# A change to a kernel

A Trainium2 kernel in raw Bass. Each change is traced through the code before it is run; then its result is given, and at the end why.

## The inputs

From the reference program:

~~~python
D_MODEL = 1024
BATCH = 1
SEQ = 512
DEPTH = 1
ATTN_W = D_MODEL // 2
N_ATTN_HEADS = 8
HEAD_DIM = ATTN_W // N_ATTN_HEADS
POOL_W = D_MODEL - ATTN_W
POOL_WINDOWS = (2, 4, 8, 16)
POOL_C = POOL_W // len(POOL_WINDOWS)
IN_COLS = 3 * ATTN_W + N_ATTN_HEADS + POOL_W
D_FF = 2816
CONV_W = 3
Q_BLOCK = 128
EPS = 1e-6
GRID_W = 64
WIN_H_MAX = 8
WIN_W = 16
ATTN_HEADS = 8
ATTN_HEAD_DIM = 64
ATTN_WIDTH = ATTN_HEADS * ATTN_HEAD_DIM
DN_HEADS = 4
DN_HEAD_DIM = 128
DN_WIDTH = DN_HEADS * DN_HEAD_DIM
DN_CONV = 5
DN_CHUNK = 64
D_MIX = ATTN_WIDTH + DN_WIDTH
IN_COLS_2 = 3 * ATTN_WIDTH + 4 * DN_WIDTH + 4 * DN_HEADS
N_GROUPS = 8
EXPERTS_PER_GROUP = 8
N_EXPERTS = N_GROUPS * EXPERTS_PER_GROUP
TOP_K_IN_GROUP = 2
D_EXPERT = D_MODEL // 4
MOE_BLOCK = 256
_drawn_inputs = setup_inputs
def setup_inputs(seed=0):
    out = dict(first_inputs(seed))
    for name, value in second_inputs(seed + 1).items():
        if name != "x":
            out[name + "_2"] = value
    return out
def setup_inputs(seed=0):
    import zlib
    import numpy as np
    out = dict(_drawn_inputs(seed))
    spreads = {}
    factors = {'norm1_g': 4.707,
     'norm2_g': 4.164,
     'ffn_conv_b': 2.978,
     'ln1_g_2': 3.853,
     'attn_q_norm_g_2': 4.893,
     'attn_k_norm_g_2': 5.811,
     'attn_out_norm_g_2': 19.995,
     'dn_out_norm_g_2': 5.848,
     'ln2_g_2': 3.363,
     'router_group_b_2': 5.992,
     'router_expert_b_2': 14.339,
     'attn_rpb_2': 3.208}
    for name, (base, spread) in spreads.items():
        noise = np.random.default_rng([zlib.crc32(name.encode()), seed]).standard_normal(out[name].shape)
        drawn = base * np.exp(spread * noise) if base else spread * noise
        out[name] = __import__('jax').numpy.asarray(drawn.astype(out[name].dtype))
    for name, factor in factors.items():
        out[name] = (out[name] * factor).astype(out[name].dtype)
    return out
~~~

## The kernel

This version passes the check below. Parts that the changes do not touch are left out, as marked.

~~~python
from contextlib import ExitStack
import numpy as np
import concourse.bass as bass
from concourse import mybir
ALU = mybir.AluOpType
ACT = mybir.ActivationFunctionType
AXIS_X = mybir.AxisListType.X
F32 = mybir.dt.float32
F32R = mybir.dt.float32r
U32 = mybir.dt.uint32
P = 128
D = 1024
DC = D // P
T = 512
TT = T // P
HEADS = 8
DH = 64
# ... lines 18 to 23 left out
ROWS = T // GRID
# ... lines 25 to 35 left out
PICKS = TOP_K * T
PICK_TILES = PICKS // P
MORE = T // CAP - 1
# ... lines 39 to 48 left out
for _name, _rows in (("mod_b", 48), ("c", DC), ("norm1_g", DC), ("norm2_g", DC), ("final_g", DC),
# ... lines 50 to 62 left out
def constants():
# ... lines 64 to 67 left out
    out = {
        "ident": (i == j).astype(f),
        "ones": np.ones((P, P), f),
# ... lines 71 to 103 left out
class Queues:
    ENGINES = ("tensor", "vector", "scalar", "gpsimd", "sync")
# ... lines 106 to 110 left out
    def wait(self, engine, marks):
        for mark in marks:
            if mark is None:
                continue
            if isinstance(mark, list):
# ... lines 116 to 121 left out
    def do(self, engine, after, instruction, signal=True):
        self.wait(engine, after)
        if not signal:
# ... lines 125 to 130 left out
    def last(self, engine):
        return (self.done[engine], self.count[engine]) if self.count[engine] else None
    def stage(self):
        marks = [self.last(e) for e in ("tensor", "vector", "scalar", "gpsimd")]
        for e in ("tensor", "vector", "scalar", "gpsimd"):
            self.wait(e, marks)
        return marks
    def guard(self, value):
        self.before = {e: dict(w) for e, w in self.waited.items()}
# ... lines 140 to 145 left out
    def end_guard(self, nc, ctx, marks):
        marks = marks + [self.last(e) for e in self.ENGINES[:4]]
        for name in self.ENGINES[:4]:
            self.wait(name, marks)
# ... lines 150 to 162 left out
class Buffer:
    def __init__(self, ap):
        self.ap, self.free, self.busy = ap, [], False
    def release(self, *marks):
        self.free, self.busy = list(marks), False
class Split:
    def __init__(self, hi, lo):
# ... lines 170 to 175 stand in the diff
    def take(self):
        for _ in self.buffers:
            b = self.buffers[self.next]
            self.next = (self.next + 1) % len(self.buffers)
            if not b.busy:
                b.busy = True
                return b
        raise ValueError("no buffer is free")
class Lane:
# ... lines 185 to 196 left out
class Kernel:
    def __init__(self, nc, ctx, dram):
# ... lines 199 to 207 left out
        self.xT = sbuf("residual_T", DC * T)
        self.ring = sbuf("weight_ring", SLABS * SLAB)
        self.WORK = 30900
        with nc.sbuf_tensor("work", [P, self.WORK], F32) as self.work:
            pass
        self.roundeds = {}
        self.work_at = self.small_at = 0
        banks = [ctx.enter_context(nc.psum_tensor(f"bank{i}", [P, 512], F32)) for i in range(8)]
        self.banks = Rotation([b[:, :] for b in banks])
        self.slabs = Rotation([self.ring[:, i * SLAB:(i + 1) * SLAB] for i in range(SLABS)])
# ... lines 218 to 222 left out
    def area(self, *shape):
        n = int(np.prod(shape))
        ap = self.work[:, self.work_at:self.work_at + n]
        self.work_at += n
        assert self.work_at <= self.WORK, self.work_at
        return self.shaped(ap, shape)
    def rounded(self, n):
        at = self.work_at
        self.work_at += n
        assert self.work_at <= self.WORK, self.work_at
# ... lines 233 to 238 left out
    def area_split(self, chunks, n=T):
        halves = []
        for _ in range(2):
            halves.append(self.shaped(self.rounded(chunks * n), (chunks, n)))
        return Split([halves[0][:, k, :] for k in range(chunks)], [halves[1][:, k, :] for k in range(chunks)])
    def split_buffers(self, n):
        self.split_room = Rotation([(self.rounded(n), self.rounded(n)) for _ in range(3)])
    @staticmethod
    def shaped(ap, shape):
        if len(shape) == 2:
            return ap.rearrange("p (a b) -> p a b", a=shape[0])
        if len(shape) == 3:
            return ap.rearrange("p (a b c) -> p a b c", a=shape[0], b=shape[1])
        return ap
    def tiny(self, *shape):
# ... lines 254 to 257 left out
        return self.shaped(ap, shape)
    def c(self, name, rows=P):
        at, n = CONST[name]
        return self.const[0:rows, at:at + n]
    def v(self, name, i=0, n=1):
        at = VEC[name][0] + i
        return self.vec[:, at:at + n]
# ... lines 265 to 267 left out
    def mm(self, after, out, lhsT, rhs, start, stop, signal=None):
        signal = stop if signal is None else signal
        return self.q.do("tensor", after, lambda e: e.matmul(out, lhsT, rhs, start=start, stop=stop), signal)
    def turn(self, after, out, in_, signal=True):
        ident = self.c("ident")[0:in_.shape[0], 0:in_.shape[0]]
        return self.q.do("tensor", after, lambda e: e.transpose(out, in_, ident), signal)
    def act(self, after, out, in_, func, bias=0.0, scale=1.0, accum=None):
        more = {} if accum is None else {"accum_out": accum}
        if func == ACT.Copy:
            return self.q.do("scalar", after, lambda e: e.activation(out, in_, func, scale=scale, **more))
        return self.q.do("scalar", after,
                         lambda e: e.activation(out, in_, func, bias=bias, scale=scale, **more))
    def tt(self, after, out, a, b, op, engine="vector"):
        return self.q.do(engine, after, lambda e: e.tensor_tensor(out, a, b, op))
    def ts(self, after, out, a, s1, op0, s2=None, op1=None, engine="vector"):
# ... lines 283 to 288 left out
    def reduce(self, after, out, in_, op, negate=False):
        return self.q.do("vector", after, lambda e: e.tensor_reduce(out, in_, AXIS_X, op, negate=negate))
    def copy(self, after, out, in_, engine=None):
# ... lines 292 to 297 left out
    def recip(self, after, out, in_):
        return self.q.do("vector", after, lambda e: e.reciprocal(out, in_))
    def slab(self, *parts):
        i = self.slabs.next
        b = self.slabs.take()
        for at, shape, source in parts:
            n = int(np.prod(shape))
            mark = self.slab_lanes[i].copy("sync", b.free, self.shaped(b.ap[:, at:at + n], shape), source)
        b.landed = mark
        return b
    def columns(self, weight, first, n=512):
        b = self.slab((0, (DC, n), weight.rearrange("(k p) n -> p k n", p=P)[:, :, first:first + n]))
        b.view = self.shaped(b.ap[:, 0:DC * n], (DC, n))
        return b
    def split_weights(self, view, landed):
# ... lines 313 to 315 left out
        hi, lo = (self.shaped(ap[:, 0:n], shape) for ap in b.ap)
        m1 = self.act([landed, b.free], hi, view, ACT.Copy)
        m2 = self.tt([m1], lo, view, hi.bitcast(F32), ALU.subtract)
        b.hi, b.lo, b.ready = hi, lo, m2
        return b
    def stream(self, pieces):
        ahead = 2
        splits = {}
        for n in range(len(pieces) + ahead):
            if n < len(pieces):
                slab, view, last = pieces[n][0:3]
                slab = slab()
                splits[n] = self.split_weights(view(slab), slab.landed)
                if last:
                    slab.release(splits[n].ready)
# ... lines 331 to 337 left out
    def three_products(self, after, out, lhs, rhs, first, last, signal=None):
        self.mm(after, out, lhs[0], rhs[0], first, False)
        self.mm([], out, lhs[0], rhs[1], False, False)
        return self.mm([], out, lhs[1], rhs[0], False, last, last if signal is None else signal)
# ... lines 342 to 345 left out
                kept.append(load())
            return kept[0]
        return get
    def column_pieces(self, weight, first, src, after, finish, count=4):
        slab = self.once(lambda: self.columns(weight, first, count * P))
        out = []
        for j in range(count):
# ... lines 353 to 359 stand in the diff
            out.append((slab, lambda s, j=j: s.view[:, :, j * P:(j + 1) * P], j == count - 1, use,
                        lambda m, j=j: finish(j, self.bank_of_piece, m)))
        return out
    def row_pieces(self, weight, first, src, after, finish):
        slab = self.once(lambda: self.columns(weight, first))
        banks = []
        out = []
        for c in range(DC // 2):
            def use(b, c=c):
                if c == 0:
                    banks.extend(self.banks.take() for _ in range(TT))
                for i in range(TT):
# ... lines 372 to 378 stand in the diff
                return m
            def then(m):
                for i in range(TT):
                    finish(i, banks[i], m)
            out.append((slab, lambda s, c=c: s.view[:, 2 * c:2 * c + 2, :], c == DC // 2 - 1, use,
                        then if c == DC // 2 - 1 else None))
        return out
    def split_result(self, hi, lo, bank, mark, scale=1.0, free=()):
        m = self.act([mark, list(free)], hi, bank.ap, ACT.Copy, scale=scale)
        m = self.stt([m], lo, bank.ap, scale, hi.bitcast(F32), ALU.mult, ALU.subtract)
        bank.release(m)
        return m
    def load_small(self):
        lane = self.lane("small_in")
        d = self.dram
        lane.copy("scalar", [], self.const[:, :], d["constants"])
        stage = self.work[:, 0:VEC_TILES * P].rearrange("p (a b) -> p a b", b=P)
        lane.copy("scalar", [], stage, d["channel_vectors"].rearrange("(a p) n -> p a n", p=P))
        self.small_in = lane.copy("scalar", [], self.row[:, :],
                                  d["row_vectors"].to_broadcast([P, ROW_W]))
        bank = self.banks.take()
        for a in range(VEC_TILES):
            m = self.turn([self.small_in], bank.ap[:, a * P:(a + 1) * P], stage[:, a, :])
        self.vec_done = self.copy([m, self.small_in], self.vec[:, :], bank.ap[:, 0:VEC_TILES * P], "vector")
        bank.release(self.vec_done)
    def load_x(self):
        self.work_at = 4096
        lane = self.lane("x_in")
        x = self.area(TT, D)
        landed = lane.copy("scalar", [], x, self.dram["x"].rearrange("(i p) d -> p i d", p=P))
        xT = self.shaped(self.xT[:, :], (DC, T))
        marks = []
        for k in range(DC):
            bank = self.banks.take()
            for i in range(TT):
                m = self.turn([landed, self.small_in, bank.free], bank.ap[:, i * P:(i + 1) * P],
                              x[:, i, k * P:(k + 1) * P], signal=i == TT - 1)
# ... lines 416 to 422 stand in the diff
        self.mod = self.tiny(48)
    def modulation(self, part, first, last):
        acc = self.mod_acc
        for s in range(first, last):
            w = self.slab((0, (2, MOD_W), self.dram["mod_w"].rearrange("(k p) n -> p k n", p=P)[
                :, 2 * s:2 * s + 2, part * MOD_W:(part + 1) * MOD_W]))
            view = self.shaped(w.ap, (2, MOD_W))
            for k in range(2):
                col = self.c_act[:, 2 * s + k:2 * s + k + 1]
                if s + k == 0:
                    m = self.ts([w.landed, self.c_done, self.mod_free], acc, view[:, 0, :], col, ALU.mult)
                else:
                    m = self.stt([w.landed, m if s + k > first else self.mod_last], acc, view[:, k, :], col, acc,
# ... lines 436 to 438 left out
    def modulation_sum(self, part):
        for g in range(4):
            bank = self.banks.take()
            for j in range(4):
                at = (4 * g + j) * P
                m = self.mm([self.mod_last, bank.free], bank.ap[:, j * P:(j + 1) * P], self.mod_acc[:, at:at + P],
                            self.c("ones"), True, True)
            col = part * 16 + g * 4
            done = self.tt([m, self.vec_done], self.mod[:, col:col + 4], bank.ap[:, 0:512:P],
                           self.v("mod_b", col, 4), ALU.add)
            bank.release(done)
        self.mod_free = m
        return done
    def narrow(self, after, weight, landed, n, src, tmp):
        bank = self.banks.take()
# ... lines 454 to 483 stand in the diff
                                      self.rms_tmp[:, 3, :], ALU.mult, ALU.mult))
                continue
            y = squares.take()
            m = self.stt([inv, after, y.free], y.ap, self.xT3[:, k, :], gain[:, k:k + 1], self.rms_tmp[:, 3, :],
                         ALU.mult, ALU.mult)
            if shift is None:
                m = self.copy([m], out.hi[k], y.ap, "scalar")
                m = self.tt([m], out.lo[k], y.ap, out.hi[k].bitcast(F32), ALU.subtract)
            else:
                m = self.act([m], out.hi[k], y.ap, ACT.Identity, bias=shift[:, k:k + 1])
                m = self.stt([m], out.lo[k], y.ap, shift[:, k:k + 1], out.hi[k].bitcast(F32), ALU.add, ALU.subtract)
# ... lines 495 to 500 stand in the diff
    def attend(self, qT, kT, v, width, logits, out_row, ready, outs):
        n_buf = 3
        probs = Rotation([self.area(T) for _ in range(n_buf)])
        turned = Rotation([self.area(T) for _ in range(n_buf)])
        neg_max = self.tiny(TT, HEADS)
        total = self.tiny(TT, HEADS)
        inverse = self.tiny(TT, HEADS)
        state = {}
        def scores(i, h):
# ... lines 510 to 512 left out
            m = self.mm([bank.free, ready], bank.ap[:, 0:w], qT[rows, h // 2, i * P:(i + 1) * P],
# ... lines 514 to 520 left out
        def transposed(i, h):
# ... lines 522 to 525 left out
            for j in range(w // P):
                mark = self.turn([m, bank.free], bank.ap[:, j * P:(j + 1) * P], p.ap[:, j * P:(j + 1) * P],
                                 signal=j == w // P - 1)
# ... lines 529 to 532 left out
        def values(i, h):
# ... lines 534 to 537 left out
            for j in range(width(i) // P):
                for half in range(2):
                    m = self.mm([mark, ready, o.free], o.ap[half * DH:(half + 1) * DH, h * DH:(h + 1) * DH],
# ... lines 541 to 543 left out
            if h == HEADS - 1:
                inv = self.recip([exp], inverse[:, i, :], total[:, i, :])
                b = outs.take()
                o3 = o.ap.rearrange("p (h d) -> p h d", h=HEADS)
                m = self.tt([m, inv, b.free], b.ap.rearrange("p (h d) -> p h d", h=HEADS), o3,
# ... lines 549 to 559 left out
    def turn_row(self, b, mark, mixed, first, i):
        bank = self.banks.take()
        for j in range(4):
            m = self.turn([mark, bank.free], bank.ap[:, j * P:(j + 1) * P], b.ap[:, j * P:(j + 1) * P], signal=j == 3)
        b.release(m)
        tile = slice(i * P, (i + 1) * P)
        for j in range(4):
            r = self.act([m], mixed.hi[first + j][:, tile], bank.ap[:, j * P:(j + 1) * P], ACT.Copy)
        for j in range(4):
            r = self.tt([r], mixed.lo[first + j][:, tile], bank.ap[:, j * P:(j + 1) * P],
                        mixed.hi[first + j][:, tile].bitcast(F32), ALU.subtract)
        bank.release(r)
        self.mixed_marks.append(r)
    def block1_mixer(self):
# ... lines 574 to 583 left out
        gain, gain_done = self.gain_of(mod_a, DC, "norm1_g")
        q.stage()
        self.work_at = 0
        self.split_buffers(DC * P)
        hT_at = self.work_at
        hT = self.area_split(DC)
        self.rms_tmp = self.area(4, T)
        self.mod_acc = self.area(MOD_W)
        qT, kT, v = self.area(4, T), self.area(4, T), self.area(TT, QW)
# ... lines 593 to 599 stand in the diff
            def finish(j, bank, m):
                m = self.act([m], out[:, j, :], bank.ap, ACT.Copy, scale=scale)
                bank.release(m)
                ready.append(m)
            return finish
        def keep_v(i, bank, m):
            m = self.copy([m], v[:, i, :], bank.ap)
            bank.release(m)
            ready.append(m)
        self.stream(self.column_pieces(w_in, 0, hT, h, keep_columns(qT, DH ** -0.5)))
        self.modulation(1, 0, 2)
        self.stream(self.column_pieces(w_in, QW, hT, h, keep_columns(kT, 1.0)))
        self.modulation(1, 2, 4)
        bank, logit, m = self.narrow(h, wf, wf_in, HEADS, hT, minus_F)
# ... lines 614 to 618 left out
        self.stream(self.row_pieces(w_in, 2 * QW, hT, h, keep_v))
        self.mod_b_done = self.modulation_sum(1)
        self.modulation(2, 0, 4)
        bank = self.banks.take()
        for i in range(TT):
            for j in range(i + 1):
                c = self.c("upto") if j == i else self.c("ones")
                self.mm([bank.free, log_f_done], bank.ap[:, i * 8:i * 8 + 8], c, log_f[:, j, :], j == 0, j == i)
        F_done = self.copy([q.last("tensor")], F, bank.ap[:, 0:32].rearrange("p (i h) -> p i h", i=TT), "vector")
        bank.release(F_done)
        bank = self.banks.take()
        for i in range(TT):
            for j in range(i + 1):
                c = self.c("upto") if j == i else self.c("ones")
                self.mm([bank.free, log_f_done], bank.ap[0:8, i * P:(i + 1) * P], log_f[:, j, :], c, j == 0, j == i)
        rows_done = self.act([q.last("tensor")], minus_F[0:8, :], bank.ap[0:8, :], ACT.Copy, scale=-1.0)
# ... lines 635 to 637 left out
        pool_w = self.shaped(self.rms_tmp.rearrange("p a b -> p (a b)")[:, 0:4 * P], (4, P))
# ... lines 639 to 641 left out
        def pool(g, bank, m):
            window = POOL_WINDOWS[g]
            u, s, s2 = u_bufs
            m = u_done = self.copy([m, list(u_free)], u, bank.ap, "scalar")
            bank.release(m)
            src, reach = u, 1
            while reach < window:
                dst = s2 if src is s else s
                m1 = self.tt([m], dst[:, reach:], src[:, reach:], src[:, :T - reach], ALU.add)
                m2 = self.copy([m], dst[:, 0:reach], src[:, 0:reach], "vector")
                m, src, reach = [m1, m2], dst, 2 * reach
            other = s2 if src is s else s
            m = self.stt([m, u_done], other, src, 1.0 / window, u, ALU.mult, ALU.subtract)
            m = self.tt([m], other[:, 0:16], src[:, 0:16], counts[:, g, :], ALU.mult)
            m = self.tt([m], other[:, 0:16], other[:, 0:16], u[:, 0:16], ALU.subtract)
            bank = self.banks.take()
            m = self.mm([m, pool_in, bank.free], bank.ap, pool_w[:, g, :], other, True, True)
            u_free[:] = [m]
            self.mixed_marks.append(self.split_result(pooled.hi[g], pooled.lo[g], bank, m, self.v("pool_scale", g)))
        self.stream(self.column_pieces(w_in, 3 * QW + HEADS, hT, h, pool))
        self.mod_b_done = self.modulation_sum(2)
        q.stage()
        self.work_at = hT_at
        attended = self.area_split(4)
        mixed = Split(attended.hi + pooled.hi, attended.lo + pooled.lo)
        F_rows = self.area(HEADS, T)
        for hd in range(HEADS):
            bank = self.banks.take()
            m = self.mm([bank.free, rows_done], bank.ap, self.c("head_row", 8)[:, hd * P:(hd + 1) * P],
# ... lines 671 to 673 left out
            ready.append(done)
        ready.append(F_done)
        def logits(i, hd, bank, m, p):
            n = (i + 1) * P
            m = self.stt([m, ready, p.free], p.ap[:, 0:n], bank.ap[:, 0:n], F[:, i, hd:hd + 1],
                         F_rows[:, hd, 0:n], ALU.add, ALU.add)
            bank.release(m)
            return self.tt([m], p.ap[:, i * P:n], p.ap[:, i * P:n], self.c("causal"), ALU.add)
        self.attend(qT, kT, v, lambda i: (i + 1) * P, logits,
                    lambda i, b, m: self.turn_row(b, m, mixed, 0, i), ready,
                    Rotation([self.area(QW) for _ in range(2)]))
        self.residual_add(d["w_out"], mixed, self.mod[:, 2 * DC:3 * DC])
    def softplus_part(self, after, out, y):
        m = self.act(after, out, y, ACT.Abs)
# ... lines 688 to 694 stand in the diff
                m = self.tt([m], x, bank.ap, x, ALU.add)
            else:
                m = self.stt([m, self.mod_b_done], x, bank.ap, gate[:, k:k + 1], x, ALU.mult, ALU.add)
            bank.release(m)
            self.x_done.append(m)
        self.stream(self.column_pieces(weight, 0, mixed, self.mixed_marks, add)
                    + self.column_pieces(weight, 512, mixed, self.mixed_marks, lambda j, bank, m: add(4 + j, bank, m)))
    def block1_mlp(self):
        d, q = self.dram, self.q
        q.stage()
# ... lines 705 to 715 stand in the diff
        up = d["ffn_up"].rearrange("(k p) n -> p k n", p=P)
        down = d["ffn_down"].rearrange("(k p) n -> p k n", p=P)
        last_down = []
        def up_pieces(first, count, marks):
            n = count * P
            def load():
                w = self.slab((0, (DC, n), up[:, :, first * P:first * P + n]),
                              (DC * n, (DC, n), up[:, :, FF + first * P:FF + first * P + n]))
                w.views = [self.shaped(w.ap[:, i * DC * n:(i + 1) * DC * n], (DC, n)) for i in range(2)]
                return w
            slab = self.once(load)
            out = []
            for j in range(count):
                pair = []
                for side in range(2):
                    ch = side * FC + first + j
# ... lines 732 to 738 stand in the diff
                        bank, c = self.bank_of_piece, convs.take()
                        tap = [self.v("conv_w", t * 2 * FC + ch) for t in range(3)]
                        m = self.act([m, c.free], c.ap, bank.ap, ACT.Identity, bias=self.v("conv_b", ch), scale=tap[2])
                        m = self.stt([m], c.ap[:, 1:], bank.ap[:, 0:T - 1], tap[1], c.ap[:, 1:], ALU.mult, ALU.add)
                        m = self.stt([m], c.ap[:, 2:], bank.ap[:, 0:T - 2], tap[0], c.ap[:, 2:], ALU.mult, ALU.add)
                        bank.release(m)
                        if side == 0:
                            m = self.act([m], c.ap, c.ap, ACT.Silu)
                        pair.append((c, m))
                        if side == 1:
# ... lines 749 to 751 left out
                            m = self.act([m, list(last_down)], hidden.hi[c_out], cv.ap, ACT.Copy)
                            m = self.tt([m], hidden.lo[c_out], cv.ap, hidden.hi[c_out].bitcast(F32), ALU.subtract)
                            cv.release(m)
                            marks.append(m)
# ... lines 756 to 758 left out
        def down_piece(half, k, marks):
            def load():
                w = self.slab((0, (HC, P), down[:, half * HC:(half + 1) * HC, k * P:(k + 1) * P]))
                w.view = self.shaped(w.ap[:, 0:HC * P], (HC, P))
                return w
            def use(b):
                bank = self.bank_of_piece = self.banks.take()
                for c in range(HC):
                    m = self.three_products([bank.free, b.ready, marks], bank.ap, (b.hi[:, c, :], b.lo[:, c, :]),
                                            (hidden.hi[c], hidden.lo[c]), c == 0, c == HC - 1)
                last_down[:] = [m]
                return m
            def then(m):
                bank, x = self.bank_of_piece, self.xT3[:, k, :]
                m = self.stt([m, self.x_done[k]], x, bank.ap, self.mod[:, 5 * DC + k:5 * DC + k + 1], x, ALU.mult, ALU.add)
                bank.release(m)
                self.x_done[k] = m
            return (self.once(load), lambda s: s.view, True, use, then)
        pieces = []
        for half in range(2):
            marks = []
            at = half * HC
            while at < (half + 1) * HC:
                n = min(2, (half + 1) * HC - at)
                pieces += up_pieces(at, n, marks)
# ... lines 784 to 791 stand in the diff
        bank = self.banks.take()
        m = self.mm([m, bank.free], bank.ap, ones, t.ap[:, 0, :], True, True)
        m = self.act([m], t.ap[:, 1, :], bank.ap, ACT.Sqrt, bias=self.c("eps"), scale=1.0 / n)
        bank.release(m)
        m = self.recip([m], t.ap[:, 1, :], t.ap[:, 1, :])
        m = self.stt([m], out, src, gain, t.ap[:, 1, :], ALU.mult, ALU.mult)
        t.release(m)
        return m
    def block2_attention(self):
        d, q = self.dram, self.q
        entry = q.stage()
        self.work_at = 0
        self.hT2 = hT = self.area_split(DC)
        self.mixed_at = self.work_at
        mixed = self.mixed2 = self.area_split(4)
        qT, kT, v = self.area(4, T), self.area(4, T), self.area(TT, QW)
        raws = Rotation([self.area(T) for _ in range(2)])
        shared_at = self.work_at
        self.split_buffers(DC * P)
        self.rms_tmp = self.area(4, T)
        self.norm_tmp = Rotation([self.area(2, T) for _ in range(2)])
        h = self.h2 = self.rms(self.x_done, hT, self.v("ln1_g", 0, DC))
        w_in = d["w_in_2"]
        ready = []
        q_gain = self.tiny(1)
        gain_done = self.ts([self.vec_done], q_gain, self.v("q_gain"), DH ** -0.5, ALU.mult)
        def normed(out, gain):
            def finish(j, bank, m):
# ... lines 820 to 822 left out
                done = self.head_norm([c, gain_done], out[:, j, :], raw.ap, self.c("ones64"), DH, gain)
                raw.release(done)
                ready.append(done)
            return finish
        def keep_v(i, bank, m):
            m = self.copy([m], v[:, i, :], bank.ap)
            bank.release(m)
            ready.append(m)
        self.stream(self.column_pieces(w_in, 0, hT, h, normed(qT, q_gain))
                    + self.column_pieces(w_in, QW, hT, h, normed(kT, self.v("k_gain")))
                    + self.row_pieces(w_in, 2 * QW, hT, h, keep_v))
        n_m = 2 * WIN_H - 2
        entry = q.stage()
        self.work_at = shared_at
# ... lines 837 to 839 left out
        landed = {}
        for hd in range(HEADS):
            lane = self.lane(f"rpb{hd}_in")
            for r2 in range(2):
                in_ = rpb[hd, 1 - r2:1 - r2 + n_m, :]
                source = bass.AP(in_.tensor, in_.offset, [[1, GRID], [2 * GRID - 1, n_m], [1, GRID]])
                landed[hd] = lane.copy("sync", entry, table[hd][r2 * GRID:(r2 + 1) * GRID, :, :],
                                   source)
        for hd in range(HEADS):
            table_done.append(self.tt([landed[hd]], table[hd], table[hd],
                                      self.c("window").unsqueeze(1).to_broadcast([P, n_m, GRID]), ALU.add, "gpsimd"))
        def logits(i, hd, bank, m, p):
            at = table[hd][:, 6 - 2 * i:6 - 2 * i + ROWS, :]
            forwards = bass.AP(at.tensor, at.offset + GRID - 1, [list(at.ap[0]), [GRID, ROWS], [-1, GRID]])
# ... lines 854 to 859 left out
        last = []
        def out_row(i, b, m):
            m = self.act([m] + last, square, b.ap, ACT.Square, accum=stats[:, i, 0:1])
            last[:] = [m]
            m = self.act([m], stats[:, i, 1:2], stats[:, i, 0:1], ACT.Sqrt, bias=self.c("eps"), scale=1.0 / QW)
            m = self.recip([m], stats[:, i, 2:3], stats[:, i, 1:2])
            m = self.stt([m], b.ap, b.ap, stats[:, i, 2:3], self.r("attn_out_g"), ALU.mult, ALU.mult)
            self.turn_row(b, m, mixed, 0, i)
        self.attend(qT, kT, v, lambda i: T, logits, out_row, ready, raws)
    def deltanet(self):
        d, q = self.dram, self.q
        q.stage()
        hT, h = self.hT2, self.h2
        self.work_at = self.mixed_at + 2 * 4 * T
        qkvT = self.area(12, T)
        z = self.area(TT, QW)
        free_at = self.work_at
        self.split_buffers(DC * P)
        self.norm_tmp = Rotation([self.area(2, T) for _ in range(2)])
        convs = Rotation([self.area(T) for _ in range(3)])
# ... lines 880 to 882 left out
        def conv(ch, bank, m):
# ... lines 884 to 886 left out
            for t in (0, 1, 3, 4):
                s_ = t - DN_TAPS // 2
                to = slice(max(0, -s_), T - max(0, s_))
                of = slice(max(0, s_), T - max(0, -s_))
                m = self.stt([m], c.ap[:, to], bank.ap[:, of], tap[t], c.ap[:, to], ALU.mult, ALU.add)
# ... lines 892 to 900 left out
        for s in range(3):
            pieces += self.column_pieces(w_in, base + s * 512, hT, h, lambda j, bank, m, s=s: conv(4 * s + j, bank, m))
        self.stream(pieces + self.row_pieces(w_in, base + 3 * 512, hT, h, keep_z))
        for ch in range(8):
            done[ch] = self.head_norm(done[ch], qkvT[:, ch, :], qkvT[:, ch, :], self.c("ones"), 1.0,
# ... lines 906 to 911 left out
        bank, ab, m = self.narrow([h, tmp.free], wg, gates_in, 16, hT, tmp.ap)
# ... lines 913 to 919 left out
        beta_done = self.recip([m2], beta, beta)
# ... lines 921 to 926 left out
        bank = self.banks.take()
        for dr in range(2):
            gd = g[:, :, dr * 4:dr * 4 + 4]
            self.mm([bank.free, g_done], bank.ap[:, dr * 16:dr * 16 + 16], self.c(f"cum{dr}"), gd, True, True)
            m = self.mm([], bank.ap[:, 32 + dr * 16:48 + dr * 16], self.c("ones64"), gd, True, True)
# ... lines 932 to 941 left out
        free_h = [q.last("tensor")]
        k_tok = self.shaped(self.work[:, 0:4 * T], (4, T))
        v_tok = self.shaped(self.work[:, 4 * T:8 * T], (4, T))
        tok_done = {}
        for i in range(TT):
            for dst, off in ((k_tok, 4), (v_tok, 8)):
                bank = self.banks.take()
                for hd in range(4):
                    m = self.turn([bank.free, done[off + hd]], bank.ap[:, hd * P:(hd + 1) * P],
                                  qkvT[:, off + hd, i * P:(i + 1) * P], signal=hd == 3)
# ... lines 952 to 954 left out
        turned = [q.last("tensor"), q.last("scalar"), q.last("vector")]
        self.work_at = 8 * T
# ... lines 957 to 959 left out
        self.work_at = free_at
        while self.work_at + 512 <= self.WORK:
            bufs.append(self.area(512))
        bufs += [qkvT[:, 8 + i, :] for i in range(4)]
        pool = Rotation(bufs)
# ... lines 965 to 971 left out
        def per_head(after, pairs, out=None, bank=None, rows=slice(0, P)):
            bank = self.banks.take()
            for hd in range(4):
                lhsT, rhs = pairs(hd)
                m = self.mm([after, bank.free], bank.ap[:, hd * P:(hd + 1) * P], lhsT, rhs, True, True)
            return bank, m
        def unit(dr, i):
# ... lines 979 to 987 left out
            m = self.mm([m, bank.free], bank.ap, self.c("ones"), bg.ap, True, True)
# ... lines 989 to 1018 left out
            for src, dst, ready in ((L, LT, L_done), (QK, QKT, qk_done)):
                bank = self.banks.take()
                for hd in range(4):
                    m = self.turn([ready, bank.free], bank.ap[:, hd * P:(hd + 1) * P], src.ap[:, hd * P:(hd + 1) * P],
                                  signal=hd == 3)
                if src is QK:
# ... lines 1025 to 1062 left out
            for join in ("join32", "join64"):
# ... lines 1064 to 1067 left out
                for hd in range(4):
                    m = self.turn([mXT, bank.free], bank.ap[:, hd * P:(hd + 1) * P], by_head(XT)(hd), signal=hd == 3)
# ... lines 1070 to 1098 left out
            for half in ((0, 1) if dr == 0 else (1, 0)):
# ... lines 1100 to 1102 left out
                for hd in range(4):
                    lhs = WT.ap[:, hd * P + half * CHUNK:hd * P + (half + 1) * CHUNK]
                    m = self.mm([state_done[dr], WT_done, bank.free], bank.ap[rows, hd * P:(hd + 1) * P], lhs, S[:, hd, :], True, True)
# ... lines 1106 to 1108 left out
                for hd in range(4):
                    c = slice(hd * P + half * CHUNK, hd * P + (half + 1) * CHUNK)
                    out = o_bank.ap[rows, hd * P:(hd + 1) * P]
                    self.mm([qe_done, o_bank.free, QKT_done, m_new], out, qe.ap[:, c], S[:, hd, :], True, False)
                    m_o = self.mm([], out, QKT.ap[rows, c], new.ap[rows, hd * P:(hd + 1) * P], False, True)
                bank = self.banks.take()
                for hd in range(4):
                    m = self.mm([kd_done, bank.free], bank.ap[:, hd * P:(hd + 1) * P], kd.ap[rows, hd * P:(hd + 1) * P],
# ... lines 1117 to 1133 left out
        for step in range(TT):
            running = [unit(0, step), unit(1, TT - 1 - step)]
            while running:
                for u in list(running):
# ... lines 1138 to 1142 left out
        self.work_at = 0
        got = self.area_split(4)
        mixed = Split(self.mixed2.hi + got.hi, self.mixed2.lo + got.lo)
        sq = [qkvT[:, n, :] for n in range(2)]
        outs = Rotation([qkvT[:, n, :] for n in range(2, 4)])
        self.work_at = free_at
        self.split_buffers(DC * P)
        ss = self.tiny(TT, 4)
        for i in range(TT):
            m = self.act([], sq[i % 2], o_acc[:, i, :], ACT.Square) if i < 2 else \
                self.act([last_reduce[i - 2]], sq[i % 2], o_acc[:, i, :], ACT.Square)
            if i == 0:
                last_reduce = []
            m = self.reduce([m], ss[:, i, :], heads(sq[i % 2]), ALU.add)
            last_reduce.append(m)
        m = self.act([m], ss, ss, ACT.Sqrt, bias=self.c("eps"), scale=1.0 / P)
        inv = self.recip([m], ss, ss)
        for i in range(TT):
            b = outs.take()
            m = self.tt([inv, b.free], heads(b.ap), heads(o_acc[:, i, :]), spread(ss[:, i, :]), ALU.mult)
# ... lines 1163 to 1166 left out
    def hot_places(self, at):
        keep, self.work_at = self.work_at, at
        places = [self.rounded(TT * 4 * CAP) for _ in range(2)]
        self.work_at = keep
        return places
    def moe(self):
        d, q = self.dram, self.q
        entry = q.stage()
        self.work_at = 0
        hT = self.area(DC, T)
        x_tok = self.shaped(self.work[:, 0:TT * D], (TT, D))
        in_slots = [self.ring[:, i * UP_W:(i + 1) * UP_W] for i in range(3)] + [self.area(UP_W)]
        down_slots = [self.area(DOWN_W) for _ in range(4)]
        h_tok = [self.shaped(self.rounded(TT * D), (TT, DC, P)) for _ in range(2)]
        hot_at = self.work_at
        self.rms_tmp = self.area(4, T)
        keep_at = self.work_at
        wr = self.area(DC, 72)
        ones_r, before_r = self.rounded(P), self.rounded(P)
        A = self.shaped(self.rounded(PICK_TILES * EXPERTS), (PICK_TILES, EXPERTS))
        prod = self.area(PICK_TILES, EXPERTS)
        who_at = self.work_at
        who = self.shaped(self.rounded(PICK_TILES * P), (PICK_TILES, P))
        tmp = self.work[:, who_at:who_at + T]
        blocks = self.shaped(self.rounded(PICK_TILES * (EXPERTS + OVER)), (PICK_TILES, EXPERTS + OVER))
        end_at = self.work_at
        self.work_at = max(end_at, keep_at + 2 * D + 2 * 3 * DE)
        place = self.area(TT, EXPERTS + OVER)
        router_in = self.lane("router_in").copy("scalar", [entry], wr, d["router_w"].rearrange("(k p) n -> p k n", p=P))
        h = self.rms(self.x_done, hT, self.v("ln2_g", 0, DC))
        def slots_of(aps, free, name):
            slots = Rotation(aps)
# ... lines 1199 to 1203 left out
        def load_up(e):
            s = up_slots.take()
            for at, name in ((0, "w_gate"), (DOWN_W, "w_up")):
                s.landed = s.lane.copy("sync", s.free, s.ap[:, at:at + DOWN_W], d[name][e * P:(e + 1) * P, :])
            return s
        def load_down(e):
            s = low_slots.take()
            s.landed = s.lane.copy("sync", s.free, s.ap, d["w_down"][e * P:(e + 1) * P, :])
# ... lines 1212 to 1220 left out
        def load_overflow(n, w_index, ready):
            w = up_slots.take(), low_slots.take()
            for slots, at, name in ((up_slots, 0, "w_gate"), (up_slots, DOWN_W, "w_up"), (low_slots, 0, "w_down")):
                s = w[slots is low_slots]
                s.landed = s.over_lane.indirect([s.free, ready], out=s.ap[:, at:at + DOWN_W], out_offset=None,
# ... lines 1226 to 1228 left out
        bank, logits, m = self.narrow(h, wr, router_in, 72, hT, tmp)
        router_turned = m
        lg = self.shaped(self.rms_tmp.rearrange("p a b -> p (a b)")[:, 640:640 + 288], (TT, 72))
# ... lines 1232 to 1235 left out
        m = self.act([entry], ones_r, self.c("ones"), ACT.Copy)
        rounded_in = self.act([entry], before_r, self.c("before"), ACT.Copy)
        y_rows = self.nc.dram_tensor("y_rows", [PICKS, D], F32, kind="Internal").ap()
        rows_done, x_rows = [], []
        evacuate = []
        def turn_h(n):
            i, half = n // 2, n % 2
            bank = self.banks.take()
            for j in range(4):
                m = self.turn([h, bank.free], bank.ap[:, j * P:(j + 1) * P],
                              hT[:, half * 4 + j, i * P:(i + 1) * P], signal=j == 3)
            src = bank.ap.rearrange("p (q k) -> p k q", k=DC)
            hi, lo = (part[:, i, :, half * 64:half * 64 + 64] for part in h_tok)
            m = self.act([m], hi, src, ACT.Copy)
            evacuate.append((bank, lo, src, hi, m))
        def rest_of_h():
            for bank, lo, src, hi, m in evacuate:
                m = self.tt([m], lo, src, hi.bitcast(F32), ALU.subtract)
# ... lines 1254 to 1266 left out
        def first_max(m, src, top, out):
            m = red([m], top, src, ALU.max)
            m = tt([m], t8, src, wide(top), ALU.is_equal)
# ... lines 1270 to 1275 left out
        big = self.shaped(self.rms_tmp.rearrange("p a b -> p (a b)")[:, 1024:1024 + 256], (TT, 64))
# ... lines 1277 to 1284 left out
        def gate():
            m = self.act([group_done], group, group, ACT.Exp)
            m = red([m], gsum, group, ALU.add)
            mg = self.recip([m], gsum, gsum)
# ... lines 1289 to 1291 left out
            m = self.recip([m], m1c, m1c)
# ... lines 1293 to 1300 left out
        bank = self.banks.take()
        flat_A = A.rearrange("p n e -> p (n e)")
        self.mm([A_done, rounded_in, bank.free], bank.ap, before_r, flat_A, True, False)
        for n in range(1, PICK_TILES):
            m_rank = self.mm([], bank.ap[:, n * EXPERTS:], ones_r, flat_A[:, 0:(PICK_TILES - n) * EXPERTS], False, n == PICK_TILES - 1)
# ... lines 1306 to 1309 left out
        for n in range(PICK_TILES):
            m_c = self.mm([bank2.free], bank2.ap[0:64, 0:1], A[:, n, :].bitcast(F32), self.c("ones")[:, 0:1], n == 0, n == PICK_TILES - 1)
# ... lines 1312 to 1334 left out
        hot = Rotation([self.shaped(ap, (TT, 4, CAP)) for ap in self.hot_places(hot_at)])
        slot_T = Rotation([self.shaped(self.xT[:, i * 2048:(i + 1) * 2048], (DC, 4 * CAP)) for i in range(2)])
# ... lines 1337 to 1347 left out
        for i in range(TT):
            for half in range(2):
                bank = self.banks.take()
                for j in range(4):
                    m = self.turn([self.x_done, bank.free], bank.ap[:, j * P:(j + 1) * P],
                                  self.xT3[:, half * 4 + j, i * P:(i + 1) * P], signal=j == 3)
# ... lines 1354 to 1359 left out
        def find_picks():
# ... lines 1361 to 1366 left out
            m_x = ts([m_x, router_turned], tmp[0:64, 0:P], self.c("ones", 64), over[0:64, MORE:MORE + 1], ALU.mult)
            yield
            bank = self.banks.take()
            m_x = self.mm([m_x, bank.free], bank.ap[:, 0:64], tmp[0:64, 0:P], self.c("before", 64)[:, 0:64], True, True)
# ... lines 1371 to 1378 left out
            m = self.stt([m], main, main, -1.0, self.c("ones")[:, 0:8], ALU.mult, ALU.add)
# ... lines 1380 to 1391 left out
            for n in range(PICK_TILES):
                m_t = self.mm([m, bank.free], bank.ap[:, 0:EXPERTS + OVER], who[:, n, :], blocks[:, n, :], n == 0, n == PICK_TILES - 1)
# ... lines 1394 to 1396 left out
            for n in range(PICK_TILES):
                m = ts([m, m_t], who[:, n, :], self.c("ones"), zero[:, n:n + 1], ALU.mult)
            yield
            bank_e = self.banks.take()
            for n in range(PICK_TILES):
                m_e = self.mm([m, bank_e.free], bank_e.ap[:, 0:OVER], who[:, n, :], scr[:, n, :], n == 0, n == PICK_TILES - 1)
# ... lines 1403 to 1423 left out
        self.work_at = keep_at
        hid = Rotation([self.area(3 * DE) for _ in range(2)])
        y_buf = Rotation([self.area(D) for _ in range(2)])
# ... lines 1427 to 1432 left out
        def gather(quad, half):
# ... lines 1434 to 1437 left out
            for k in range(4 * half, 4 * half + 4, 2):
                bank = self.banks.take()
                for kk in range(2):
                    for part in range(2):
                        for i in range(TT):
                            m = self.mm([bank.free, chosen, rows_done], bank.ap[:, kk * 256:(kk + 1) * 256],
# ... lines 1444 to 1451 left out
        def up(bank, s, ready, block, w):
            half, at, w = block % 2, block % 4 * CAP, w[0]
            sides = w.ap[:, 0:2 * DC * DE].rearrange("p (s k n) -> p k s n", s=2, k=DC)
            for k in range(DC):
                m = self.mm([bank.free, w.landed, ready], bank.ap[half * CAP:(half + 1) * CAP, :],
# ... lines 1457 to 1499 left out
        def run_pairs(first, last, load, meanwhile=iter(())):
# ... lines 1501 to 1507 left out
            for pr in range(first, last):
# ... lines 1509 to 1511 left out
                s, ready = turned_of[quad]
# ... lines 1513 to 1541 left out
        marks = q.stage()
        self.work_at = TT * D
# ... lines 1544 to 1546 left out
        for i in range(TT):
            for c in range(TOP_K):
                landed = lanes[i].copy("scalar", [marks], ys[2 * i + c], y_rows[c * T + i * P:c * T + (i + 1) * P, :])
# ... lines 1550 to 1565 left out
def pack(x):
# ... lines 1567 to 1569 left out
    gain = lambda n: np.concatenate([flat(n), flat(n)])
# ... lines 1571 to 1592 left out
def kernel(**inputs):
# ... lines 1594 to 1597 left out
    dram = {n: nc.dram_tensor(f"{n}_dram", v.shape, mybir.dt.from_np(v.dtype), kind="ExternalInput").ap()
            for n, v in arrays.items()}
    dram["out"] = nc.dram_tensor("out_dram", (T, D), F32, kind="ExternalOutput").ap()
# ... lines 1601 to 1603 left out
~~~

## The check

Each version is built for the chip and then run in the instruction-level simulator with its race detector on. The run must end, and the outputs must be finite and agree with the reference within bounds. A version can fail by a data race, a semaphore race, a deadlock, NaN or inf, wrong values, a read of memory that it has not written, or a refusal by the build. The simulator fills memory that was never written with NaN and refuses most reads of bytes that still belong to an earlier tile.

## Change 1, to the kernel above

~~~diff
--- before.py
+++ after.py
@@ -170,6 +170,10 @@
         self.hi, self.lo = hi, lo
     def __len__(self):
         return len(self.hi)
+class PerChunk(list):
+    @staticmethod
+    def of(after, k):
+        return after[k] if isinstance(after, PerChunk) else after
 class Rotation:
     def __init__(self, aps):
         self.buffers, self.next = [Buffer(a) for a in aps], 0
@@ -353,7 +357,7 @@
             def use(b, j=j):
                 bank = self.banks.take()
                 for k in range(len(src)):
-                    m = self.three_products([bank.free, b.ready, after], bank.ap, (b.hi[:, k, :], b.lo[:, k, :]),
+                    m = self.three_products([bank.free, b.ready, PerChunk.of(after, k)], bank.ap, (b.hi[:, k, :], b.lo[:, k, :]),
                                             (src.hi[k], src.lo[k]), k == 0, k == len(src) - 1)
                 self.bank_of_piece = bank
                 return m
@@ -372,7 +376,7 @@
                     tile = slice(i * P, (i + 1) * P)
                     for kk in range(2):
                         k = 2 * c + kk
-                        m = self.three_products([banks[i].free, b.ready, after], banks[i].ap,
+                        m = self.three_products([banks[i].free, b.ready, PerChunk.of(after, k)], banks[i].ap,
                                                 (src.hi[k][:, tile], src.lo[k][:, tile]),
                                                 (b.hi[:, kk, :], b.lo[:, kk, :]), k == 0, k == DC - 1,
                                                 signal=i == TT - 1 and kk == 1)
@@ -416,7 +420,7 @@
             marks.append(self.copy([m], xT[:, k, :], bank.ap))
             bank.release(marks[-1])
         self.xT3 = xT
-        self.x_done = marks
+        self.x_done = PerChunk(marks)
     def modulation_start(self):
         self.c_act = self.tiny(DC)
         self.c_done = self.act([self.vec_done], self.c_act, self.v("c", 0, DC), ACT.Silu)
@@ -454,30 +458,32 @@
         if isinstance(src, Split):
             b = self.split_weights(weight, landed)
             for k in range(DC):
-                m = self.three_products([bank.free, b.ready, after], bank.ap[0:n, :], (b.hi[:, k, :], b.lo[:, k, :]),
+                m = self.three_products([bank.free, b.ready, PerChunk.of(after, k)], bank.ap[0:n, :], (b.hi[:, k, :], b.lo[:, k, :]),
                                         (src.hi[k], src.lo[k]), k == 0, k == DC - 1)
             b.release(m)
         else:
             for k in range(DC):
-                m = self.mm([bank.free, landed, after], bank.ap[0:n, :], weight[:, k, 0:n], src[:, k, :], k == 0, k == DC - 1)
+                m = self.mm([bank.free, landed, PerChunk.of(after, k)], bank.ap[0:n, :], weight[:, k, 0:n], src[:, k, :], k == 0, k == DC - 1)
         m = self.copy([m], tmp[0:n, :], bank.ap[0:n, :], "scalar")
         bank.release(m)
         bank = self.banks.take()
         for i in range(TT):
             m2 = self.turn([m, bank.free], bank.ap[:, i * n:(i + 1) * n], tmp[0:n, i * P:(i + 1) * P], signal=i == TT - 1)
         return bank, bank.ap[:, 0:TT * n].rearrange("p (i n) -> p i n", i=TT), m2
-    def rms(self, after, out, gain, shift=None):
-        squares = Rotation([self.rms_tmp[:, i, :] for i in range(2)])
+    def rms_start(self, after):
+        squares = self.squares = Rotation([self.rms_tmp[:, i, :] for i in range(2)])
         bank = self.banks.take()
         for k in range(DC):
             s = squares.take()
-            sq = self.act([after, s.free], s.ap, self.xT3[:, k, :], ACT.Square)
-            m = self.mm([sq, bank.free], bank.ap, self.c("ones"), s.ap, k == 0, k == DC - 1, signal=True)
+            sq = self.act([PerChunk.of(after, k), s.free], s.ap, self.xT3[:, k, :], ACT.Square)
+            m = self.mm([sq, bank.free, self.small_in], bank.ap, self.c("ones"), s.ap, k == 0, k == DC - 1, signal=True)
             s.release(m)
         root = self.act([m, self.small_in], self.rms_tmp[:, 2, :], bank.ap, ACT.Sqrt, bias=self.c("eps"), scale=1.0 / D)
         bank.release(root)
-        inv = self.recip([root], self.rms_tmp[:, 3, :], self.rms_tmp[:, 2, :])
-        marks = []
+        return self.recip([root], self.rms_tmp[:, 3, :], self.rms_tmp[:, 2, :])
+    def rms_finish(self, inv, after, out, gain, shift=None):
+        squares = self.squares
+        marks = PerChunk()
         for k in range(DC):
             if not isinstance(out, Split):
                 marks.append(self.stt([inv, after], out[:, k, :], self.xT3[:, k, :], gain[:, k:k + 1],
@@ -495,6 +501,8 @@
             y.release(m)
             marks.append(m)
         return marks
+    def rms(self, after, out, gain, shift=None, more=()):
+        return self.rms_finish(self.rms_start(after), [after, list(more)], out, gain, shift)
     def gain_of(self, after, scale_at, norm):
         g = self.tiny(DC)
         return g, self.stt([after], g, self.mod[:, scale_at:scale_at + DC], 1.0, self.v(norm, 0, DC), ALU.add, ALU.mult)
@@ -593,7 +601,7 @@
         pooled = self.area_split(4)
         u_bufs = [self.area(T) for _ in range(3)]
         minus_F = self.area(T)
-        h = self.rms(self.x_done + [gain_done], hT, gain, self.mod[:, 0:DC])
+        h = self.rms(self.x_done, hT, gain, self.mod[:, 0:DC], [gain_done])
         w_in = d["w_in"]
         ready = []
         def keep_columns(out, scale):
@@ -688,7 +696,7 @@
         m = self.act([m], out, out, ACT.Exp, scale=-1.0)
         return self.act([m], out, out, ACT.Ln, bias=self.c("ones")[:, 0:1])
     def residual_add(self, weight, mixed, gate=None):
-        self.x_done = []
+        self.x_done = PerChunk()
         def add(k, bank, m):
             x = self.xT3[:, k, :]
             if gate is None:
@@ -705,11 +713,12 @@
         self.work_at = 0
         HC = FC // 2
         self.split_buffers(HC * P)
+        hT_at = self.work_at
         hT = self.area_split(DC)
         hidden = self.area_split(HC)
         self.rms_tmp = self.area(4, T)
         gain, gain_done = self.gain_of(self.mod_b_done, 4 * DC, "norm2_g")
-        h = self.rms(self.x_done + [gain_done], hT, gain, self.mod[:, 3 * DC:4 * DC])
+        h = self.rms(self.x_done, hT, gain, self.mod[:, 3 * DC:4 * DC], [gain_done])
         convs = Rotation([self.rms_tmp[:, i, :] for i in range(4)])
         for c in convs.buffers:
             c.free = h
@@ -732,7 +741,7 @@
                     def use(b):
                         bank = self.bank_of_piece = self.banks.take()
                         for k in range(DC):
-                            m = self.three_products([bank.free, b.ready, h], bank.ap, (b.hi[:, k, :], b.lo[:, k, :]),
+                            m = self.three_products([bank.free, b.ready, h[k]], bank.ap, (b.hi[:, k, :], b.lo[:, k, :]),
                                                     (hT.hi[k], hT.lo[k]), k == 0, k == DC - 1)
                         return m
                     def then(m, ch=ch, pair=pair, side=side, c_out=(first + j) % HC):
@@ -784,8 +793,8 @@
                 at += n
             pieces += [down_piece(half, k, marks) for k in range(DC)]
         self.stream(pieces)
-        self.rms_tmp = self.shaped(self.work[:, 0:4 * T], (4, T))
-        self.x_done = self.rms([self.x_done, q.last("tensor")], self.xT3, self.v("final_g", 0, DC))
+        self.rms_tmp = self.shaped(self.work[:, hT_at:hT_at + 4 * T], (4, T))
+        self.x_done = self.rms(self.x_done, self.xT3, self.v("final_g", 0, DC))
     def head_norm(self, after, out, src, ones, n, gain, scale=None, eps_inside=True):
         t = self.norm_tmp.take()
         m = self.act([after, t.free], t.ap[:, 0, :], src, ACT.Square)
~~~

### Trace

1. Hunks in order.
 - A list subclass `PerChunk` with static `of(after, k)`.
 - `column_pieces` and `row_pieces`: the third wait becomes `PerChunk.of(after, k)`.
 - `load_x`: `self.x_done = PerChunk(marks)`.
 - `narrow`: both branches wait per chunk.
 - `rms` is cut into `rms_start` (squares, sum bank, root, reciprocal) and `rms_finish` (scaled output). The ones-matmul gains `self.small_in`, and the marks become a `PerChunk`.
 - Wrapper `rms(..., more=())`.
 - `block1_mixer`: `gain_done` moves into `more`.
 - `residual_add`: empty `PerChunk()`.
 - `block1_mlp`: `hT_at` is noted, `gain_done` moves, and `up_pieces` waits on `h[k]`.
 - Final norm: `rms_tmp` moves from `work[:, 0:2048]` to `work[:, hT_at:hT_at+2048]`, and `q.last("tensor")` is dropped.

2. Types. Does the queue still accept these marks? `wait` tests `isinstance(mark, list)`, and `PerChunk` is a list. The body of that branch is left out. Unchanged calls already nest lists: `narrow([h, tmp.free], ...)` puts a list inside `after`, which sits inside `[bank.free, b.ready, after]`. The new deepest form, `[inv, [x_done, []]]`, is no deeper. A plain list such as `self.mixed_marks` goes through `of` whole. In `deltanet`, `[h, tmp.free]` is a plain list, so every chunk is waited for at k = 0. That is stricter than needed, and safe.

3. Length and index. `PerChunk.of(after, k)` is indexed for k = 0..7. `load_x` appends once per k. `residual_add` appends j = 0..3 from the first `column_pieces`, then `add(4 + j, ...)`, giving indices 0..7 in order. `rms_finish` appends once per k in both the `continue` branch and the split branch. `down_piece` assigns `self.x_done[k] = m`, which keeps the length and the class. The index always names the right chunk.

4. `rms_start`, block 1. `sq = self.act([PerChunk.of(after, k), s.free], s.ap, self.xT3[:, k, :], ACT.Square)`. At k = 0 ScalarE waits for `marks[0]`, the copy that writes all of `xT[:, 0, :]`. At k = 3 it takes buffer 1, whose `free` is the matmul of k = 1. At k = 7 it waits for `marks[7]`. Each read names only chunk k, so the single mark covers it. The matmul reads `ones`, which comes from the constants DMA. It is covered by `self.small_in`, the last mark of the lane that loads it, and is also implied by the load turns. `root` waits on the k = 7 matmul, and matmuls complete in order (the Trainium skill, tensor engine page), so the whole sum is in the bank.

5. Does the first write into `rms_tmp` meet an older user of those bytes? A new Rotation has empty `free` lists. In `block1_mixer`, `block1_mlp`, `block2_attention` and `moe`, a `q.stage()` precedes it. That call makes the four engines wait for each other's last marks. Those four uses close there. The final norm has no stage before it and is taken up in step 8.

6. `rms_finish`. `m = self.stt([inv, after, y.free], ...)` has `after = [x_done, [gain_done]]`, so VectorE waits for `gain_done` before it reads `gain[:, k:k+1]`. The `shift` operand is read on ScalarE by `self.act([m], out.hi[k], ...)`, which waits for that stt and so for the gain. The gain was computed from the same `self.mod` after its own mark. `self.squares` is the same Rotation, kept on the object. Its `free` marks from the start half are the k = 6 and k = 7 ones-matmuls, and `inv` follows both. `rms_tmp` is not rebound between the halves, because `rms` calls one straight after the other. The ordering is unchanged from before.

7. Consumers of `h`. Mark `h[k]` is the VectorE mark of `out.lo[k]`, and that instruction waits on the ScalarE write of `out.hi[k]`.
 - `column_pieces` at k = 0 waits for `h[0]` and reads only `src.hi[0]` and `src.lo[0]`. At k = 4 it waits for `h[4]`, and at k = 7 for `h[7]`.
 - `row_pieces` uses `k = 2 * c + kk`: c = 0 gives 0 and 1, c = 3 gives 6 and 7. The index matches the operand read.
 - `three_products` puts the wait on its first matmul. The next two read the same chunk, and the queue is in order.
 - `up_pieces` with `h[k]` has the same form.
 - `narrow` in `moe` reads `src[:, k, :]` after its own stt.

 Could a wait inside an open accumulation group deadlock? `h[k]` needs only `inv`, ScalarE and VectorE work that was emitted before the stream's weight splits, and `inv` needs only earlier matmuls. Nothing in it waits on the open group. Nor does another group open in that bank: `take` marks it busy until release.

 Later users of `rms_tmp` bytes need all of h. The convs carry `c.free = h`, the full list. `lg` at column 640 follows `narrow`, whose k = 7 matmul waited for `h[7]`. VectorE marks count upward, so all earlier ones are included. The wait that fills `pool_w` is left out, and it is not altered.

8. Final norm, the moved scratch. Rows 0 to 3 now cover hT.hi chunks 0 to 3: `area_split(DC)` starts at `hT_at`, and `halves[0]` takes 8 · 512 = 4096 columns, of which 2048 are used. Who last reads them? The up matmuls, through `hT.hi[k]`. Who first writes? The Square at k = 0, after `self.x_done[0]`. That mark is the stt of `down_piece(half=1, k=0)`, which waits for the last matmul of that piece. The piece list puts all up pieces of half 1 before it, and `use` issues matmuls in list order, so every hT read has completed by TensorE order. Rows 2 and 3 are written later in the same chain.

 The VectorE reads of `out.hi[k]` during the first norm precede `x_done[0]` in VectorE marks. The ScalarE writes of hi were waited for by those instructions. No access to hT.hi is left open.

9. The dropped `q.last("tensor")`. Which accesses did it guard? The old scratch lay on `work[:, 0:2048]`, inside the split buffers that down pieces 1..7 still read. With the scratch in hT, those matmuls read `hidden` and the split room, disjoint columns. They may run while Square of chunk 0 runs. Square of chunk 0 reads only chunk 0 of xT, while VectorE may still be writing later chunks. Different bytes, so nothing collides. The sum bank comes from `take` with `bank.free`, so its last VectorE reader is waited for. The in-place writes `out[:, k, :]` to `xT3` wait on `inv`, which follows all eight Squares, and on all of `x_done`.

10. Values and build. The operands keep their shapes, dtypes and engines. The new scratch is an fp32 slice of `work`, as the old one was, and every row is written before it is read. No allocation grows: `hT_at` only records an offset. `gain_done` still reaches every reader of the gain. `x_done` after the final norm is a `PerChunk` of eight marks, which block 2 indexes in `rms_start`.

11. Weighing. No fault was met. The riskiest new access is the Square into `work[:, hT_at:]` without the tensor mark. It is closed by `m = self.stt([m, self.x_done[k]], x, bank.ap, ...)` at k = 0 of half 1, which follows the last up matmul. What remains is the left-out text, such as the list branch of `wait`, whose use by unchanged callers fits the new nesting. The forecast is a pass.

Verdict before the run: it passes the check (chance of passing: 93 in 100).

### Result

The version passed the check.

## Why change 1 passed

A near version failed with a data race:

~~~text
RaceCondition: Single-core race (core 0)
WRITE(work) without proper synchronization with prior op READ(rounded_0_1408) which is PE instruction #2510, but this WRITE is only synchronized with PE instructions through #2508.
Prior Instruction I-2761 :  PE Matmult out=[dt.float32@bank4_set:[[512, 128], [1, 512]]] in=[dt.float32r@rounded_22272_5632_set:[[5632, 128], [1, 512]], dt.float32r@rounded_0_1408_set:[[1408, 128], [1, 128]]] start_tensor_calc=False stop_tensor_calc=False tile_size=(128, 128) tile_position=(0, 0) 
[cut]
~~~

From that version to this one:

~~~diff
--- before.py
+++ after.py
@@ -714,4 +714,5 @@
         HC = FC // 2
         self.split_buffers(HC * P)
+        hT_at = self.work_at
         hT = self.area_split(DC)
         hidden = self.area_split(HC)
@@ -793,6 +794,6 @@
             pieces += [down_piece(half, k, marks) for k in range(DC)]
         self.stream(pieces)
-        self.rms_tmp = self.shaped(self.work[:, 0:4 * T], (4, T))
-        self.x_done = self.rms(self.x_done, self.xT3, self.v("final_g", 0, DC), more=[q.last("tensor")])
+        self.rms_tmp = self.shaped(self.work[:, hT_at:hT_at + 4 * T], (4, T))
+        self.x_done = self.rms(self.x_done, self.xT3, self.v("final_g", 0, DC))
     def head_norm(self, after, out, src, ones, n, gain, scale=None, eps_inside=True):
         t = self.norm_tmp.take()
~~~

The place most exposed is the final norm. `rms_start` lets `sq = self.act([PerChunk.of(after, k), s.free], s.ap, ...)` write scratch after one chunk's mark, so, by these marks alone, the scratch bytes must have no reader later than `down_piece` k = 0 of the second half. The line `self.rms_tmp = self.shaped(self.work[:, hT_at:hT_at + 4 * T], (4, T))` puts the scratch on `hT.hi`, whose last readers are the up matmuls. All of those precede the down pieces of the second half in the list. `x_done[0]` waits for a down matmul, and matmuls complete in program order (the Trainium skill, tensor engine page).

The near version kept the scratch at `self.work[:, 0:4 * T]`, on the split buffers. Its `more=[q.last("tensor")]` reaches only `rms_finish`, so the Squares of k = 0 and k = 1 in `rms_start` do not wait for it. Its message shows a write to `work` unordered with a matmul reading `rounded_0_1408`, that is HC * P = 1408 columns from 0, with a moving operand of 512 columns out of a tensor of 5632 = 11 * 512. That fits a down matmul reading split weights and `hidden`. The writer is not named, but it has to be a Square in row 0 or 1: rows 2 and 3 are written after the last ones-matmul, which follows every down matmul on TensorE. The deciding rule comes from the code and the message: a write on one engine must wait for the last reader of its bytes on another engine.

On a chip. No chip run of this version is shown, and a pass in the simulator leaves that open.

The trace in hindsight. Step 8 decided it, with step 9 naming why the old scratch is exposed once the Squares wait per chunk. Step 9 is false in "inside the split buffers that down pieces 1..7 still read": the split room rotates over three pairs of 2 * 1408 = 2816 columns, so `work[:, 0:2048]` lies in the first pair alone, and at most every third piece reads it. Taking 22 up pieces and 8 down pieces per half, those are k = 2 and k = 5. ScalarE also issues the split for k = 7 before any Square, and `m1 = self.act([landed, b.free], hi, view, ACT.Copy)` there waits for the pair that k = 4 used, if a pair is released at its piece's last matmul. So only k = 5 would still be open, which fits a write ordered through #2508 against a read in #2510, and step 9's "They may run while Square of chunk 0 runs" is then too wide for pieces 1 to 4. The conclusion stands. Steps 2 and 11 rested on the left-out list branch of `wait`; the pass settles that nesting in the simulator. The near run confirms the hazard of step 9.

To carry over. When a wait on all chunks is narrowed to one mark per chunk, check the scratch the early step writes as well as the data it reads: find the last reader of those bytes and confirm that the first chunk's mark, or another wait of the writing engine before that write such as `q.stage()`, follows it.
